# A change to a kernel

A Trainium2 kernel in raw Bass. Each change is traced through the code before it is run; then its result is given, and at the end why.

## The inputs

From the reference program:

~~~python
D_MODEL = 1024
BATCH = 1
SEQ = 256
DEPTH = 2
HEAD_DIM = 64
N_Q_HEADS = 8
N_KV_HEADS = 2
GQA_GROUP = N_Q_HEADS // N_KV_HEADS
WINDOW = 128
ROPE_THETA = 10000.0
RET_HEADS = 4
RET_QK_DIM = 128
RET_V_DIM = 2 * RET_QK_DIM
RET_CHUNK = 128
RET_THETA = 10000.0
D_FF = 4 * D_MODEL
EPS = 1e-6
ATT_Q = N_Q_HEADS * HEAD_DIM
ATT_KV = N_KV_HEADS * HEAD_DIM
RET_QK = RET_HEADS * RET_QK_DIM
RET_V = RET_HEADS * RET_V_DIM
SPLIT_SIZES = (ATT_Q, ATT_KV, ATT_KV, RET_QK, RET_QK, RET_V, RET_V, D_MODEL, D_MODEL)
W_IN = sum(SPLIT_SIZES)
SPLIT_POINTS = tuple(int(v) for v in np.cumsum(SPLIT_SIZES)[:-1])
ATT_WIDTH = D_MODEL // 2
HEAD_DIM_2 = 128
ATT_HEADS = ATT_WIDTH // HEAD_DIM_2
ROT_DIM = HEAD_DIM_2 // 4
ROPE_THETA_2 = 500000.0
MOBA_BLOCK = 256
MOBA_TOPK = 3
Q_CHUNK = 128
POOL_WIDTH = D_MODEL // 2
POOL_WINDOWS = (2, 4, 8, 16)
POOL_GROUPS = len(POOL_WINDOWS)
POOL_GROUP_W = POOL_WIDTH // POOL_GROUPS
EVEN_IN = 4 * ATT_WIDTH + 2 * POOL_WIDTH
S5_STATE = 64
def setup_inputs(seed=0):
    out = dict(first_inputs(seed))
    for name, value in second_inputs(seed + 1).items():
        if name != "x":
            out[name + "_2"] = value
    return out
def setup_inputs(seed=0):
    import zlib
    import numpy as np
    out = dict(_drawn_inputs(seed))
    spreads = {}
    factors = {'o_lam_re_2': 8.0,
     'o_b_re_2': 2.979,
     'o_b_im_2': 3.315,
     'o_c_re_2': 2.919,
     'o_c_im_2': 3.127,
     'o_glu_b_2': 8.0,
     'o_ln_b_2': 8.0}
    for name, (base, spread) in spreads.items():
        noise = np.random.default_rng([zlib.crc32(name.encode()), seed]).standard_normal(out[name].shape)
        drawn = base * np.exp(spread * noise) if base else spread * noise
        out[name] = jnp.asarray(drawn.astype(out[name].dtype))
    for name, factor in factors.items():
        out[name] = (out[name] * factor).astype(out[name].dtype)
    return out
~~~

## The kernel

This version passes the check below. Parts that the changes do not touch are left out, as marked.

~~~python
from contextlib import ExitStack
import concourse.bass as bass
import numpy as np
from concourse import mybir
F32 = mybir.dt.float32
F32R = mybir.dt.float32r
ALU = mybir.AluOpType
ACT = mybir.ActivationFunctionType
AX_X = mybir.AxisListType.X
P = 128
D = 1024
SEQ = 256
DEPTH = 2
T = SEQ // P
KD = D // P
COLS = 512
KP = 4
EPS = 1e-6
FF = 4 * D
F_GROUPS = FF // COLS
HEAD = 64
# ... lines 22 to 24 left out
RET_HEADS = 4
RET_QK = 128
RET_V = 256
# ... lines 28 to 30 left out
POOL_PAD = 16
S5_STATE = 64
S5_IN = 16
S5_TILES = 16
CONV_K = 31
HALF = 4
# ... lines 37 to 40 left out
RQ, RK, AQ, AKV, RV0, RV1, RG0, RG1, GA0, GA1, GB0, GB1 = range(12)
# ... lines 42 to 46 left out
PIECE_O = PIECE_B + 4
# ... lines 48 to 53 stand in the diff
USE_O = USE_YB + 2
USE_UP = USE_O + 2
USES = USE_UP + F_GROUPS
E_PIECE = DEPTH * PIECES
E_OUT_PIECE = E_PIECE + 12
O_PIECE = E_OUT_PIECE + 4
GLU_PIECE = O_PIECE + 10
PW_PIECE = GLU_PIECE + 2
O_OUT_PIECE = PW_PIECE + 1
ALL_PIECES = O_OUT_PIECE + 4
E_USE = DEPTH * USES
E_OUT_USE = E_USE + 6
O_USE = E_OUT_USE + 2
GLU_USE = O_USE + 5
PW_USE = GLU_USE + 2
# ... lines 69 to 74 stand in the diff
V_MIX, V_MLP, V_PRE, V_LRE, V_LIM, V_PSC, V_D, V_GLUB, V_LNG, V_LNB, V_ROWS = (
    0, 16, 32, 48, 64, 80, 84, 88, 96, 100, 104)
def shape_constants():
# ... lines 78 to 84 stand in the diff
    ang = pos[:, None] * (f(10000.0) ** (-np.arange(half, dtype=f) / f(half)))[None]
    tabs["att_cos"], tabs["att_sin"] = by_tile(np.cos(ang)), by_tile(np.sin(ang))
    theta = (f(1.0) / (f(10000.0) ** np.linspace(0.0, 1.0, RET_QK // 2, dtype=f))).astype(f)
    ang = pos[:, None] * np.repeat(theta, 2)[None]
# ... lines 89 to 97 stand in the diff
    tabs["window"] = np.concatenate([causal, before, causal], axis=1)
    tabs["causal"] = np.concatenate([causal, np.zeros((P, P)), causal], axis=1)
# ... lines 100 to 103 left out
    tabs["pool_first"] = np.broadcast_to(
        np.concatenate([1.0 / np.minimum(first + 1, w) for w in POOL_WINDOWS])[None], (P, 4 * POOL_PAD))
# ... lines 106 to 112 stand in the diff
        at += a.shape[1]
    return np.ascontiguousarray(np.concatenate(list(tabs.values()), axis=1), dtype=f), where
def build_program(nc, ins, consts, where, out):
    ctx = ExitStack()
    with ctx:
        def sb(name, shape, dt=F32):
            return ctx.enter_context(nc.sbuf_tensor(name, shape, dt))
        def sem(name):
            return ctx.enter_context(nc.semaphore(name))
        const = sb("const", [P, consts.shape[1]])
        def tab(name):
# ... lines 124 to 129 stand in the diff
        x = sb("x_sb", [P, T, D])
        h = sb("h_sb", [P, T, D])
        hT_hi = sb("hT_hi", [P, KD, SEQ], F32R)
        hT_lo = sb("hT_lo", [P, KD, SEQ], F32R)
# ... lines 134 to 141 left out
        rows = sb("rows", [P, P])
        conv_rows = sb("conv_rows", [P, P])
        dt_rows = sb("dt_rows", [S5_TILES, 2, S5_STATE])
        log_dt = sb("log_dt", [S5_TILES, 2])
        vec = sb("vec", [P, V_ROWS])
# ... lines 147 to 155 stand in the diff
        top = sb("top", [P, 2, T])
# ... lines 157 to 166 left out
        s5_small = sb("s5_small", [P, 16, S5_TILES])
        ln_stat = sb("ln_stat", [P, T, 6])
# ... lines 169 to 178 stand in the diff
            if len(shape) == 3:
                return v.rearrange("p (a b c) -> p a b c", a=shape[0], b=shape[1])
            return v
        z_ret = area(0, T, 2 * RET_HEADS * RET_QK)
        z_att = area(2048, T, 768)
        z_rv = area(3584, T, D)
        z_rg = area(5632, T, D)
        z_ga = area(7680, T, D)
        z_gb = area(9728, T, D)
# ... lines 188 to 195 left out
        rk_zeta = area(17920, RET_HEADS * RET_QK)
# ... lines 197 to 204 stand in the diff
        g_final = area(12288, D)
        PW = POOL_PAD + SEQ
# ... lines 207 to 238 left out
        cat_tmp = area(13312, KD, SEQ)
        bank = ctx.enter_context(nc.psum_tensor("bank", [P, 8, 512], F32))
# ... lines 241 to 247 stand in the diff
        gfinal_landed = sem("gfinal_landed")
        poolw_landed = sem("poolw_landed")
        gpost_landed = [sem(f"gpost_landed{i}") for i in range(DEPTH)]
        s5_landed = sem("s5_landed")
        x_landed = [sem(f"x_landed{t}") for t in range(T)]
        raw_landed = [sem(f"raw_landed{i}") for i in range(RAW_RING)]
        hi_ready = sem("hi_ready")
        lo_ready = sem("lo_ready")
        piece_used = sem("piece_used")
        out0_done = sem("out0_done")
        out_free = [sem(f"out_free{i}") for i in range(2)]
        dt_spread = sem("dt_spread")
        vec_turned = sem("vec_turned")
        vec_ready = sem("vec_ready")
# ... lines 262 to 267 stand in the diff
        turned_lo = sem("turned_lo")
# ... lines 269 to 279 left out
        tanh_ready = sem("tanh_ready")
# ... lines 281 to 298 left out
        ret_scale = sem("ret_scale")
        r_ready = sem("r_ready")
        m_ready = sem("m_ready")
# ... lines 302 to 304 left out
        x_mlp = sem("x_mlp")
# ... lines 306 to 363 left out
            def link(self, ins):
                self.mark(ins)
                self.settle()
# ... lines 367 to 438 left out
        def _(sp):
            for t in range(T):
# ... lines 441 to 446 stand in the diff
                sp.dma_start(raw[:, slot, :, 0:piece.shape[2]], piece).then_inc(raw_landed[slot], 16)
                n[0] += 1
            for l in range(DEPTH):
# ... lines 450 to 454 left out
                for w in ("w_b", "w_out"):
                    for c in range(2):
                        for half in range(2):
# ... lines 458 to 464 stand in the diff
                        for b, w in enumerate(("o_c_re_2", "o_c_im_2")):
                            sp.dma_start(c_in[:, b, :, :], ins[w][0].rearrange("(j g) o p -> (g o) j p", g=8)).then_inc(s5_landed, 16)
# ... lines 467 to 495 left out
            sp.dma_start(g_post[1], ins["post_norm_g_2"][1].partition_broadcast(P)).then_inc(gpost_landed[1], 16)
            for t in range(T):
                sp.wait_ge(x_final, t + 1)
                sp.dma_start(out[0, t * P:(t + 1) * P, :], x[:, t, :]).then_inc(stored, 16)
            sp.wait_ge(stored, 16 * T)
        @block.tensor
# ... lines 502 to 522 stand in the diff
                                pe.wait_ge(turned_lo, 4 * turn + k // 2 + 1)
                            at = slice(t * P, (t + 1) * P)
# ... lines 525 to 527 left out
                        if t == 0 and i == pieces - 1:
# ... lines 529 to 540 stand in the diff
                                pe.wait_ge(turned_lo, 4 * turn + k // 2 + 1)
                            at = slice(j * P, (j + 1) * P)
# ... lines 543 to 546 left out
                            last.then_inc(out0_done, 1)
# ... lines 548 to 572 stand in the diff
                        for j in (2 * i, 2 * i + 1):
# ... lines 574 to 668 left out
            def mlp_down(l, f):
                pe.wait_ge(up_lo, 2 * (l * F_GROUPS + f + 1))
                for c in range(2):
# ... lines 672 to 674 left out
                    for t in range(T):
                        for j in range(HALF):
                            k = (f % 2) * HALF + j
                            at = slice(t * P, (t + 1) * P)
                            last = three(ACC[t][c], uT_hi[:, k, at], uT_lo[:, k, at], w_hi[:, s, j, :], w_lo[:, s, j, :],
# ... lines 680 to 686 stand in the diff
                    window(l, g)
# ... lines 688 to 709 stand in the diff
            for i in range(4):
                for j in (2 * i, 2 * i + 1):
                    for t in range(T):
                        c = (j % 2) * SEQ + t * P
                        src = (zq, zk)[j // ATT2_HEADS][:, t, (j % ATT2_HEADS) * P:(j % ATT2_HEADS + 1) * P]
# ... lines 715 to 756 left out
            for b in range(2):
                for j in range(HALF):
# ... lines 759 to 765 stand in the diff
            def drive(j):
                if j == 0:
                    for t in range(2):
                        pe.wait_ge(out_free[t], O_USE + SU + 1)
# ... lines 770 to 818 left out
        def _(act):
            order = Order(act, act_order)
            copy = ACT.Copy
            def split(p):
# ... lines 823 to 825 left out
                act.wait_ge(raw_landed[p % RAW_RING], 16 * (p // RAW_RING + 1))
                if p >= SPLIT_RING:
                    act.wait_ge(piece_used, p - SPLIT_RING + 1)
# ... lines 829 to 844 stand in the diff
                    if gain is None:
                        last = act.activation(hT_hi[:, 2 * i:2 * i + 2, :].rearrange("p k t -> p (k t)"), TURN[i], copy, scale=scale)
                    else:
                        for k in (2 * i, 2 * i + 1):
# ... lines 849 to 860 stand in the diff
            vector_rows(V_LIM, ins["o_lam_im_2"].rearrange("a g p -> (a g p)"))
# ... lines 862 to 866 left out
            act.dma_start(conv_rows[0:CONV_K * HALF, :],
                          ins["o_dw_2"].rearrange("a k (j c) -> (a k j) c", c=P)).then_inc(rows_landed, 16)
            act.dma_start(sink[:, :, :].rearrange("p l h -> p (l h)"),
                          ins["sinks"].rearrange("l h -> (l h)").partition_broadcast(P)).then_inc(sink_landed, 16)
# ... lines 871 to 885 stand in the diff
                        act.activation(rqT[:, 2 * i:2 * i + 2, :].rearrange("p h t -> p (h t)"), TURN[i], copy)\
                           .then_inc(rqT_ready, 1)
                if g == 4:
                    act.wait_ge(att_turned, 3 * l + 1)
                    act.activation(aqT[:, 0:2, :].rearrange("p i t -> p (i t)"), bank[:, 2, :], copy).then_inc(aqT_first, 1)
# ... lines 891 to 915 left out
                if g in (9, 10):
                    t = g - 9
                    act.wait_ge(ret_done, 2 * l + t + 1)
                    for hd in range(RET_HEADS):
                        src = bank[:, ((6, 7), (2, 5))[t][hd // 2], (hd % 2) * RET_V:(hd % 2 + 1) * RET_V]
                        last = act.activation(h[:, t, hd * RET_V:(hd + 1) * RET_V], src, ACT.Square,
                                              accum_out=ret_ss[:, t, hd:hd + 1])
# ... lines 923 to 946 stand in the diff
                    m = 2 * (l * F_GROUPS + f) + b
# ... lines 948 to 957 left out
            for l in range(DEPTH):
# ... lines 959 to 971 left out
                for c in range(2):
                    step(p + PIECE_O + 2 * c)
# ... lines 974 to 980 stand in the diff
                    step(p + UP_PIECE[f] + 1)
# ... lines 982 to 988 left out
                        mlp_square(l, f + 2)
# ... lines 990 to 1000 stand in the diff
            act.wait_ge(s5_decay_in, 1)
            act.activation(s5_small[:, 2, :], s5_small[:, 0, :], ACT.Exp).then_inc(s5_decay, 1)
            act.wait_ge(s5_angles, 1)
            act.activation(s5_sin[:, :, :].rearrange("p s t -> p (s t)"), s5_sin[:, :, :].rearrange("p s t -> p (s t)"),
                           ACT.Sin, scale=TWO_PI).then_inc(s5_tables, 1)
# ... lines 1006 to 1032 left out
            for hd in range(2):
                act.wait_ge(probs2_turned, hd + 1)
                act.activation(probs2T[:, hd, :], TURN[hd][:, 0:384], copy).then_inc(probs2T_act, 1)
            step(p + 11)
            evacuate(E_USE + 5, lambda t: gate_b[:, 2 * t:2 * t + 2, :], ACT.Silu)
            def cat_upper(ready, count, dst, src):
                act.wait_ge(ready, count)
                act.activation(dst, src, copy).then_inc(cat_hi, 1)
# ... lines 1041 to 1063 stand in the diff
            act.activation(c_mat[:, 0, :, :].rearrange("p j c -> p (j c)"), bank[:, 6, :], copy).then_inc(s5_mats, 1)
            act.activation(c_mat[:, 1, :, :].rearrange("p j c -> p (j c)"), bank[:, 6, :], copy, scale=-1.0).then_inc(s5_mats, 1)
            act.activation(c_mat[:, 2, :, :].rearrange("p j c -> p (j c)"), bank[:, 7, :], copy, scale=-1.0).then_inc(s5_mats, 1)
# ... lines 1067 to 1102 left out
            for b in range(2):
# ... lines 1104 to 1109 left out
                act.activation(hT_hi[:, HALF + 2 * b:HALF + 2 * b + 2, :], conv_act[:, 2 * b:2 * b + 2, :], copy).then_inc(cat_hi, 1)
            for i in range(4):
# ... lines 1112 to 1118 stand in the diff
            def split(p):
# ... lines 1120 to 1124 left out
                dve.tensor_tensor(w_lo[:, s, :, 0:n], raw[:, p % RAW_RING, :, 0:n], w_hi[:, s, :, 0:n].bitcast(F32),
# ... lines 1126 to 1140 stand in the diff
                    for k in (2 * i, 2 * i + 1):
                        last = dve.scalar_tensor_tensor(
                            out=hT_lo[:, k, :], in0=TURN[i][:, (k % 2) * SEQ:(k % 2 + 1) * SEQ],
                            scalar=scale if gain is None else vec[:, gain + k:gain + k + 1],
                            in1=hT_hi[:, k, :].bitcast(F32), op0=ALU.mult, op1=ALU.subtract)
                    last.then_inc(turned_lo, 1)
# ... lines 1147 to 1158 stand in the diff
                if n:
# ... lines 1160 to 1182 left out
            def retention_out(l, t):
                dve.wait_ge(ret_sq, 2 * l + t + 1)
                dve.tensor_scalar(ret_ms[:, t, :], ret_ss[:, t, :], 4.0 / RET_V, 4.0 * EPS, ALU.mult, ALU.add).then_inc(ret_mean, 1)
                dve.wait_ge(ret_scale, 2 * l + t + 1)
                for hd in range(RET_HEADS):
                    at = slice(hd * RET_V, (hd + 1) * RET_V)
                    src = bank[:, ((6, 7), (2, 5))[t][hd // 2], (hd % 2) * RET_V:(hd % 2 + 1) * RET_V]
                    last = dve.scalar_tensor_tensor(out=h[:, t, at], in0=src, scalar=ret_rstd[:, t, hd:hd + 1],
                                                    in1=z_rg[:, t, at], op0=ALU.mult, op1=ALU.mult)
# ... lines 1192 to 1197 stand in the diff
                        dve.wait_ge(ret_turned, 4 * l + i + 1)
# ... lines 1199 to 1239 left out
                       .then_inc(up_lo, 1)
# ... lines 1241 to 1246 stand in the diff
                    step(p + 2 * g + 1)
                    if g in (RG0, RG1):
                        for t in range(T):
                            dve.wait_ge(tanh_ready, 4 * l + 2 * (g - RG0) + t + 1)
                            dve.scalar_tensor_tensor(out=z_rg[:, t, (g - RG0) * COLS:(g - RG0 + 1) * COLS], in0=rg_tanh[:, t, :],
                                                     scalar=1.0, in1=OUT[t], op0=ALU.add, op1=ALU.mult).then_inc(out_free[t], 1)
# ... lines 1253 to 1266 left out
                for c in range(2):
                    step(p + PIECE_O + 2 * c)
                    step(p + PIECE_O + 2 * c + 1)
                    for t in range(T):
# ... lines 1271 to 1278 stand in the diff
                    mlp_square(l, f)
# ... lines 1280 to 1286 left out
                for c in range(2):
# ... lines 1288 to 1300 stand in the diff
            turn_lo(4 * DEPTH, gain=V_PRE)
            def rotate_second(g, t):
                dve.wait_ge(out_free[t], E_USE + g + 1)
                half = ROT2 // 2
# ... lines 1305 to 1374 left out
                                  gate_a[:, 2 * b:2 * b + 2, :].rearrange("p k t -> p (k t)"), ALU.mult).then_inc(cat_tmp_ready, 1)
# ... lines 1376 to 1386 stand in the diff
                step(E_OUT_PIECE + i)
# ... lines 1388 to 1496 left out
        def _(pool):
            order = Order(pool, pool_order)
            def inverse_root(dst, src, n, done):
# ... lines 1500 to 1511 stand in the diff
                order.mark(pool.tensor_tensor(s[1], lam_im, s5_dt[:, :], ALU.mult))
                order.mark(pool.tensor_tensor(s[5], lam_re, lam_re, ALU.mult))
                order.link(pool.tensor_tensor(s[13], lam_im, lam_im, ALU.mult))
                pool.tensor_tensor(s[6], s[5], s[13], ALU.add).then_inc(s5_den, 1)
# ... lines 1516 to 1551 left out
            def state_space_matrices():
# ... lines 1553 to 1575 left out
                for b in range(2):
                    for g in range(2):
                        pool.tensor_scalar(b_pad[:, b, :, g * S5_IN:(g + 1) * S5_IN], b_bar[:, 2 * b, :, :],
# ... lines 1579 to 1586 stand in the diff
                zeta = tab("zeta").unsqueeze(2).broadcast_to([P, RET_HEADS, RET_QK])
# ... lines 1588 to 1592 left out
                pool.tensor_tensor(rqT_xi[:, :, :], rqT[:, :, P:SEQ], tab("xi").rearrange("p (h i) -> p h i", h=RET_HEADS),
# ... lines 1594 to 1600 stand in the diff
                row_scale(2 * l + 2)
# ... lines 1602 to 1614 left out
    arrays, ins = {}, {}
# ... lines 1616 to 1618 left out
        ins[name] = nc.dram_tensor(f"in_{name}", a.shape, mybir.dt.from_np(a.dtype), kind="ExternalInput").ap()
    tables, where = shape_constants()
    arrays["shape_tables"] = tables
    consts = nc.dram_tensor("shape_tables", tables.shape, F32, kind="ExternalInput").ap()
# ... lines 1623 to 1626 left out
~~~

## The check

Each version is built for the chip and then run in the instruction-level simulator with its race detector on. The run must end, and the outputs must be finite and agree with the reference within bounds. A version can fail by a data race, a semaphore race, a deadlock, NaN or inf, wrong values, a read of memory that it has not written, or a refusal by the build. The simulator fills memory that was never written with NaN and refuses most reads of bytes that still belong to an earlier tile.

## Change 1, to the kernel above

~~~diff
--- before.py
+++ after.py
@@ -48,6 +48,7 @@
 PIECE_MLP = PIECE_O + 4
 UP_PIECE = [PIECE_MLP] + [PIECE_MLP + 4 * f - 2 for f in range(1, F_GROUPS)]
 DOWN_PIECE = [PIECE_MLP + 4 + 4 * f for f in range(F_GROUPS - 1)] + [PIECE_MLP + 4 * F_GROUPS - 2]
+ARENA = 19968
 PIECES = PIECE_MLP + 4 * F_GROUPS
 USE_YA = W_IN_GROUPS
 USE_YB = USE_YA + 2
@@ -69,6 +70,7 @@
 O_OUT_USE = PW_USE + 1
 CA, CB, SU, GC, GD = range(5)
 O_START = (1024, 1536, 0, 512, 2048)
+NORMS = 2 * DEPTH + 5
 RAW_RING = 2
 SPLIT_RING = 3
 AHEAD = 2
@@ -78,7 +80,7 @@
     f = np.float32
     part = np.arange(P)
     pos = np.arange(SEQ, dtype=f)
-    tabs = {"ident": np.eye(P, dtype=f)}
+    tabs = {"ident": np.eye(P, dtype=f), "minus_half": np.full((P, 4), -0.5)}
     def by_tile(a):
         return np.concatenate([a[t * P:(t + 1) * P] for t in range(T)], axis=1)
     half = HEAD // 2
@@ -89,9 +91,10 @@
     tabs["ret_cos"], tabs["ret_sin"] = by_tile(np.cos(ang)), by_tile(np.sin(ang))
     log_g = np.log(1.0 - 2.0 ** (-5.0 - np.arange(RET_HEADS)))
     rel = part[None, :] - part[:, None]
+    key_scale = RET_QK ** -0.5
     tabs["decay"] = np.concatenate(
-        [np.where(rel >= 0, np.exp(g * np.maximum(rel, 0)), 0.0) for g in log_g], axis=1)
-    tabs["zeta"] = np.exp(log_g[None] * (P - 1.0 - part)[:, None])
+        [np.where(rel >= 0, np.exp(g * np.maximum(rel, 0)), 0.0) for g in log_g], axis=1) * key_scale
+    tabs["zeta"] = np.exp(log_g[None] * (P - 1.0 - part)[:, None]) * key_scale
     tabs["xi"] = np.broadcast_to(np.exp(log_g[:, None] * (part + 1.0)[None]).reshape(1, -1), (P, RET_HEADS * P))
     causal = np.where(part[None, :] <= part[:, None], 0.0, NEG)
     before = np.where(part[None, :] > part[:, None], 0.0, NEG)
@@ -106,7 +109,6 @@
     tabs["time"] = np.broadcast_to(pos[None], (P, SEQ))
     tabs["odd_group_row"] = np.stack([(part // S5_IN) % 2 == g for g in range(2)], axis=1)
     tabs["odd_group_state"] = np.stack([part // S5_STATE == g for g in range(2)], axis=1)
-    tabs["minus_half"] = np.full((P, 4), -0.5)
     at, where = 0, {}
     for name, a in tabs.items():
         where[name] = (at, at + a.shape[1])
@@ -124,6 +126,7 @@
             a, b = where[name]
             return const[:, a:b]
         ident = tab("ident")
+        FIRST_TABLES = where["minus_half"][1]
         raw = sb("raw", [P, RAW_RING, KP, COLS])
         w_hi = sb("w_hi", [P, SPLIT_RING, KP, COLS], F32R)
         w_lo = sb("w_lo", [P, SPLIT_RING, KP, COLS], F32R)
@@ -147,9 +150,11 @@
         conv_w = sb("conv_w", [P, CONV_K, HALF])
         s5_dt = sb("s5_dt", [P, S5_TILES])
         sink = sb("sink", [P, DEPTH, Q_HEADS])
-        ssq = sb("ssq", [P, T, 2])
-        mean = sb("mean", [P, T])
-        rstd = sb("rstd", [P, T])
+        ssq = sb("ssq", [P, NORMS, T, 2])
+        mean = sb("mean", [P, NORMS, T])
+        rstd = sb("rstd", [P, NORMS, T])
+        half_rstd = sb("half_rstd", [P, DEPTH, T])
+        rstd2 = sb("rstd2", [P, DEPTH, T])
         ret_ss = sb("ret_ss", [P, T, RET_HEADS])
         ret_ms = sb("ret_ms", [P, T, RET_HEADS])
         ret_rstd = sb("ret_rstd", [P, T, RET_HEADS])
@@ -169,10 +174,10 @@
         ln_mv = sb("ln_mv", [P, T, 2])
         ln_var = sb("ln_var", [P, T])
         ln_rstd = sb("ln_rstd", [P, T])
-        arena = sb("arena", [P, 20480])
+        arena = sb("arena", [P, ARENA])
         def area(start, *shape):
             n = int(np.prod(shape))
-            assert start + n <= 20480, (start, shape)
+            assert start + n <= ARENA, (start, shape)
             v = arena[:, start:start + n]
             if len(shape) == 2:
                 return v.rearrange("p (a b) -> p a b", a=shape[0])
@@ -197,8 +202,8 @@
         probs = area(18432, 2, 384)
         probsT = area(19200, 2, 384)
         rg_tanh = z_ga[:, :, 0:512]
-        relu_buf = area(18432, 2, 512)
-        sq_buf = area(19456, 2, 512)
+        relu_buf = area(16384, 2, 512)
+        sq_buf = area(17408, 2, 512)
         s5_cos = area(0, S5_TILES, SEQ)
         s5_sin = area(4096, S5_TILES, SEQ)
         s5_tmp = area(8192, S5_TILES, SEQ)
@@ -241,7 +246,9 @@
         OUT = [bank[:, 0, :], bank[:, 1, :]]
         TURN = [bank[:, i, :] for i in (3, 4, 6, 7)]
         ACC = [[bank[:, 2, :], bank[:, 3, :]], [bank[:, 4, :], bank[:, 5, :]]]
+        ident_landed = sem("ident_landed")
         const_landed = sem("const_landed")
+        mix_landed = sem("mix_landed")
         rows_landed = sem("rows_landed")
         ldt_landed = sem("ldt_landed")
         sink_landed = sem("sink_landed")
@@ -262,6 +269,7 @@
         sq_done = sem("sq_done")
         mean_ready = sem("mean_ready")
         rstd_ready = sem("rstd_ready")
+        half_ready = sem("half_ready")
         h_ready = sem("h_ready")
         turned = sem("turned")
         turned_hi = sem("turned_hi")
@@ -441,6 +449,8 @@
                 sp.dma_start(x[:, t, :], ins["x"][0, t * P:(t + 1) * P, :]).then_inc(x_landed[t], 16)
             n = [0]
             def load(piece):
+                if n[0] == RAW_RING:
+                    sp.dma_start(const[:, FIRST_TABLES:], consts[:, FIRST_TABLES:]).then_inc(const_landed, 16)
                 slot = n[0] % RAW_RING
                 if n[0] >= RAW_RING:
                     sp.wait_ge(lo_ready, n[0] - RAW_RING + 1)
@@ -458,7 +468,8 @@
                             load(square_piece(ins[w][l], c, half))
                 for f in range(-2, F_GROUPS):
                     if l == DEPTH - 1 and f == 0:
-                        sp.wait_ge(h_ready, 4 * DEPTH)
+                        for t in range(T):
+                            sp.wait_ge(out_free[t], l * USES + USE_UP)
                         sp.dma_start(g_final, ins["g_final"].partition_broadcast(P)).then_inc(gfinal_landed, 16)
                         for b, w in enumerate(("o_b_re_2", "o_b_im_2")):
                             sp.dma_start(b_in[:, b, :, :], ins[w][0].rearrange("(s g) p i -> (g p) s i", g=2)).then_inc(s5_landed, 16)
@@ -502,21 +513,21 @@
         def _(pe):
             def piece_ready(p):
                 pe.wait_ge(lo_ready, p + 1)
-            def out_ready(n):
-                for t in range(2):
-                    if n > 0:
-                        pe.wait_ge(out_free[t], n)
+            def out_ready(n, t):
+                if n > 0:
+                    pe.wait_ge(out_free[t], n)
             def three(dst, a_hi, a_lo, b_hi, b_lo, start, stop, shared=False):
                 pe.matmul(dst, a_hi, b_hi, start=start, stop=False, skip_group_check=shared)
                 pe.matmul(dst, a_hi, b_lo, start=False, stop=False, skip_group_check=shared)
                 return pe.matmul(dst, a_lo, b_hi, start=False, stop=stop, skip_group_check=shared)
             def tokens_out(n, p0, pieces, in_hi, in_lo, width=COLS, turn=None):
-                out_ready(n)
                 for i in range(pieces):
                     p = p0 + i
                     piece_ready(p)
                     s = p % SPLIT_RING
                     for t in range(T):
+                        if i == 0:
+                            out_ready(n, t)
                         for kk in range(KP):
                             k = i * KP + kk
                             if turn is not None and t == 0 and k % 2 == 0:
@@ -529,12 +540,13 @@
                             last.then_inc(out0_done, 1)
                     last.then_inc(piece_used, 1)
             def features_out(n, p0, pieces, in_hi, in_lo, turn=None, after=None):
-                out_ready(n)
                 for i in range(pieces):
                     p = p0 + i
                     piece_ready(p)
                     s = p % SPLIT_RING
                     for j in range(HALF):
+                        if i == 0 and j % 2 == 0:
+                            out_ready(n, j // 2)
                         for kk in range(KP):
                             k = i * KP + kk
                             if turn is not None and j == 0 and k % 2 == 0:
@@ -548,25 +560,33 @@
                     last.then_inc(piece_used, 1)
                     if after is not None:
                         after(i)
-            def turn_rows(ready, need):
+            def turn_rows(src, ready, need):
                 for i in range(4):
-                    pe.wait_ge(ready, need(i))
                     for k in (2 * i, 2 * i + 1):
                         for t in range(T):
+                            if k % 2 == 0:
+                                pe.wait_ge(ready(t), need(t, i))
                             c = (k % 2) * SEQ + t * P
-                            last = pe.transpose(TURN[i][:, c:c + P], h[:, t, k * P:(k + 1) * P], ident)
+                            last = pe.transpose(TURN[i][:, c:c + P], src[:, t, k * P:(k + 1) * P], ident)
                     last.then_inc(turned, 1)
-            pe.wait_ge(const_landed, 16)
-            pe.wait_ge(rows_landed, 16 * 11)
-            pe.transpose(TURN[0][:, 0:V_ROWS], rows[0:V_ROWS, :], ident[0:V_ROWS, 0:V_ROWS]).then_inc(vec_turned, 1)
-            pe.transpose(TURN[1][:, 0:CONV_K * HALF], conv_rows[0:CONV_K * HALF, :],
-                         ident[0:CONV_K * HALF, 0:CONV_K * HALF]).then_inc(vec_turned, 1)
-            pe.wait_ge(dt_spread, 1)
-            pe.transpose(TURN[2][:, 0:S5_TILES], dt_rows[:, :, :].rearrange("s g p -> s (g p)"),
-                         ident[0:S5_TILES, 0:S5_TILES]).then_inc(vec_turned, 1)
-            pe.wait_ge(vec_ready, 3)
+            pe.wait_ge(ident_landed, 16)
+            pe.wait_ge(mix_landed, 16)
+            pe.transpose(bank[:, 5, 0:V_MLP], rows[0:V_MLP, :], ident[0:V_MLP, 0:V_MLP]).then_inc(vec_turned, 1)
+            def turn_vectors():
+                pe.wait_ge(rows_landed, 16 * 10)
+                pe.wait_ge(vec_ready, 1)
+                pe.transpose(bank[:, 5, 0:V_ROWS], rows[0:V_ROWS, :], ident[0:V_ROWS, 0:V_ROWS]).then_inc(vec_turned, 1)
+                pe.transpose(bank[:, 2, 0:CONV_K * HALF], conv_rows[0:CONV_K * HALF, :],
+                             ident[0:CONV_K * HALF, 0:CONV_K * HALF]).then_inc(vec_turned, 1)
+                pe.wait_ge(dt_spread, 1)
+                pe.transpose(bank[:, 4, 0:S5_TILES], dt_rows[:, :, :].rearrange("s g p -> s (g p)"),
+                             ident[0:S5_TILES, 0:S5_TILES]).then_inc(vec_turned, 1)
             def window(l, g):
+                if l == 0 and g == 1:
+                    turn_vectors()
                 if g == 3:
+                    if l == 0:
+                        pe.wait_ge(vec_ready, 4)
                     for t in range(T):
                         pe.wait_ge(rot_done[t], l + 1)
                     for i in range(4):
@@ -680,7 +700,10 @@
                                          start=(f == 0 and j == 0), stop=(f == F_GROUPS - 1 and j == HALF - 1))
                     last.then_inc(piece_used, 1)
             for l in range(DEPTH):
-                turn_rows(h_ready, lambda i: 4 * l + 2)
+                if l == 0:
+                    turn_rows(x, lambda t: x_landed[t], lambda t, i: 16)
+                else:
+                    turn_rows(x, lambda t: x_mlp, lambda t, i: 4 * (l - 1) + 2 * (i // 2) + t + 1)
                 for g in range(W_IN_GROUPS):
                     tokens_out(l * USES + g, l * PIECES + 2 * g, 2, hT_hi, hT_lo,
                                width=AKV_WIDTH if g == AKV else COLS, turn=4 * l if g == 0 else None)
@@ -688,22 +711,22 @@
                 pe.wait_ge(oT_lo, PAIRS * (l + 1))
                 for c in range(2):
                     tokens_out(l * USES + USE_YA + c, l * PIECES + PIECE_A + c, 1, uT_hi, uT_lo)
-                turn_rows(r_ready, lambda i: 2 * l + 2)
+                turn_rows(h, lambda t: r_ready, lambda t, i: 2 * l + t + 1)
                 for c in range(2):
                     tokens_out(l * USES + USE_YB + c, l * PIECES + PIECE_B + 2 * c, 2, hT_hi, hT_lo,
                                turn=4 * l + 1 if c == 0 else None)
-                turn_rows(m_ready, lambda i: 4 * l + 2 * (i // 2) + 2)
+                turn_rows(h, lambda t: m_ready, lambda t, i: 4 * l + 2 * (i // 2) + t + 1)
                 for c in range(2):
                     tokens_out(l * USES + USE_O + c, l * PIECES + PIECE_O + 2 * c, 2, hT_hi, hT_lo,
                                turn=4 * l + 2 if c == 0 else None)
-                turn_rows(h_ready, lambda i: 4 * l + 4)
+                turn_rows(x, lambda t: out_free[t], lambda t, i: l * USES + USE_O + i // 2 + 1)
                 mlp_up(l, 0)
                 mlp_up(l, 1)
                 for f in range(F_GROUPS):
                     mlp_down(l, f)
                     if f + 2 < F_GROUPS:
                         mlp_up(l, f + 2)
-            turn_rows(h_ready, lambda i: 4 * DEPTH + 2)
+            turn_rows(h, lambda t: h_ready, lambda t, i: t + 1)
             for g in range(3):
                 tokens_out(E_USE + g, E_PIECE + 2 * g, 2, hT_hi, hT_lo, turn=4 * DEPTH if g == 0 else None)
             pe.wait_ge(rope2_done, 2 * T)
@@ -759,7 +782,7 @@
                     last = pe.transpose(bank[:, 6 + b, j * P:(j + 1) * P], c_pad[:, b, j, :], ident)
                 last.then_inc(s5_turned, 1)
             pe.wait_ge(s5_mats, 5)
-            turn_rows(h_ready, lambda i: 4 * DEPTH + 4)
+            turn_rows(h, lambda t: h_ready, lambda t, i: T + t + 1)
             features_out(O_USE + CA, O_PIECE + 2 * CA, 2, hT_hi, hT_lo, turn=4 * DEPTH + 1)
             features_out(O_USE + CB, O_PIECE + 2 * CB, 2, hT_hi, hT_lo)
             features_out(O_USE + SU, O_PIECE + 2 * SU, 2, hT_hi, hT_lo)
@@ -829,16 +852,16 @@
                 act.activation(w_hi[:, p % SPLIT_RING, :, 0:n], raw[:, p % RAW_RING, :, 0:n], copy).then_inc(hi_ready, 1)
             def step(p):
                 split(p + AHEAD)
-            def evacuate(n, dst, func=copy, scale=1.0):
+            def evacuate(n, dst, func=copy, scale=None):
                 for t in range(2):
                     whole(act, n, t)
                     d = dst(t)
                     act.activation(d, OUT[t][:, 0:int(np.prod(d.shape[1:]))] if len(d.shape) == 2 else
                                    OUT[t].rearrange("p (a b) -> p a b", b=d.shape[2]),
-                                   func, scale=scale).then_inc(out_free[t], 1)
-            def squares(t, c):
+                                   func, scale=1.0 if scale is None else scale(t)).then_inc(out_free[t], 1)
+            def squares(n, t, c):
                 act.activation(h[:, t, c * COLS:(c + 1) * COLS], x[:, t, c * COLS:(c + 1) * COLS], ACT.Square,
-                               accum_out=ssq[:, t, c:c + 1]).then_inc(sq_done, 1)
+                               accum_out=ssq[:, n, t, c:c + 1]).then_inc(sq_done, 1)
             def turn_hi(ph, gain=None, scale=1.0):
                 for i in range(4):
                     act.wait_ge(turned, 4 * ph + i + 1)
@@ -849,12 +872,12 @@
                             last = act.activation(hT_hi[:, k, :], TURN[i][:, (k % 2) * SEQ:(k % 2 + 1) * SEQ], copy,
                                                   scale=vec[:, gain + k:gain + k + 1])
                     last.then_inc(turned_hi, 1)
-            act.dma_start(const[:, :], consts).then_inc(const_landed, 16)
+            act.dma_start(const[:, 0:FIRST_TABLES], consts[:, 0:FIRST_TABLES]).then_inc(ident_landed, 16)
+            act.dma_start(rows[V_MIX:V_MLP, :], ins["g_mix"].rearrange("l (r c) -> (l r) c", c=P)).then_inc(mix_landed, 16)
             act.dma_start(log_dt[:, :], ins["o_log_dt_2"].rearrange("a (s g) -> (a s) g", g=2)).then_inc(ldt_landed, 16)
             def vector_rows(at, v):
                 v = v.rearrange("(r c) -> r c", c=P)
                 act.dma_start(rows[at:at + v.shape[0], :], v).then_inc(rows_landed, 16)
-            vector_rows(V_MIX, ins["g_mix"].rearrange("l d -> (l d)"))
             vector_rows(V_MLP, ins["g_mlp"].rearrange("l d -> (l d)"))
             vector_rows(V_PRE, ins["pre_norm_g_2"].rearrange("l d -> (l d)"))
             vector_rows(V_LRE, ins["o_lam_re_2"].rearrange("a g p -> (a g p)"))
@@ -871,15 +894,21 @@
             for t in range(T):
                 act.wait_ge(x_landed[t], 16)
                 for c in range(2):
-                    squares(t, c)
+                    squares(0, t, c)
             split(0)
             split(1)
-            act.wait_ge(vec_turned, 3)
-            act.activation(vec[:, :], TURN[0][:, 0:V_ROWS], copy).then_inc(vec_ready, 1)
-            act.activation(conv_w[:, :, :].rearrange("p k j -> p (k j)"), TURN[1][:, 0:CONV_K * HALF], copy).then_inc(vec_ready, 1)
-            act.activation(s5_dt[:, :], TURN[2][:, 0:S5_TILES], ACT.Exp).then_inc(vec_ready, 1)
-            act.wait_ge(vec_ready, 3)
+            act.wait_ge(vec_turned, 1)
+            act.activation(vec[:, 0:V_MLP], bank[:, 5, 0:V_MLP], copy).then_inc(vec_ready, 1)
+            act.wait_ge(vec_ready, 1)
+            def vectors_turned():
+                act.wait_ge(vec_turned, 4)
+                act.activation(vec[:, V_MLP:], bank[:, 5, V_MLP:V_ROWS], copy).then_inc(vec_ready, 1)
+                act.activation(conv_w[:, :, :].rearrange("p k j -> p (k j)"), bank[:, 2, 0:CONV_K * HALF], copy).then_inc(vec_ready, 1)
+                act.activation(s5_dt[:, :], bank[:, 4, 0:S5_TILES], ACT.Exp).then_inc(vec_ready, 1)
+                act.wait_ge(vec_ready, 4)
             def window(l, g):
+                if l == 0 and g == 1:
+                    vectors_turned()
                 if g == 3:
                     for i in range(2):
                         act.wait_ge(ret_turned, 4 * l + i + 1)
@@ -923,24 +952,30 @@
                     last.then_inc(ret_sq, 1)
             def group_out(l, g):
                 n = l * USES + g
+                def full(t):
+                    return rstd[:, 2 * l, t:t + 1]
+                def half(t):
+                    return half_rstd[:, l, t:t + 1]
                 if g == RQ:
-                    evacuate(n, lambda t: z_ret[:, t, 0:512])
+                    act.wait_ge(rstd_ready, 2 * l + 1)
+                    act.wait_ge(half_ready, l + 1)
+                    evacuate(n, lambda t: z_ret[:, t, 0:512], scale=full)
                 elif g == RK:
-                    evacuate(n, lambda t: z_ret[:, t, 512:1024], scale=float(RET_QK) ** -0.5)
+                    evacuate(n, lambda t: z_ret[:, t, 512:1024], scale=full)
                 elif g == AQ:
-                    evacuate(n, lambda t: z_att[:, t, 0:512])
+                    evacuate(n, lambda t: z_att[:, t, 0:512], scale=full)
                 elif g == AKV:
-                    evacuate(n, lambda t: z_att[:, t, 512:768])
+                    evacuate(n, lambda t: z_att[:, t, 512:768], scale=full)
                 elif g in (RV0, RV1):
-                    evacuate(n, lambda t: z_rv[:, t, (g - RV0) * COLS:(g - RV0 + 1) * COLS])
+                    evacuate(n, lambda t: z_rv[:, t, (g - RV0) * COLS:(g - RV0 + 1) * COLS], scale=full)
                 elif g in (RG0, RG1):
                     for t in range(T):
                         whole(act, n, t)
-                        act.activation(rg_tanh[:, t, :], OUT[t], ACT.Tanh, scale=0.5).then_inc(tanh_ready, 1)
+                        act.activation(rg_tanh[:, t, :], OUT[t], ACT.Tanh, scale=half(t)).then_inc(tanh_ready, 1)
                 elif g in (GA0, GA1):
-                    evacuate(n, lambda t: z_ga[:, t, (g - GA0) * COLS:(g - GA0 + 1) * COLS], ACT.Tanh, scale=0.5)
+                    evacuate(n, lambda t: z_ga[:, t, (g - GA0) * COLS:(g - GA0 + 1) * COLS], ACT.Tanh, scale=half)
                 else:
-                    evacuate(n, lambda t: z_gb[:, t, (g - GB0) * COLS:(g - GB0 + 1) * COLS], ACT.Tanh, scale=0.5)
+                    evacuate(n, lambda t: z_gb[:, t, (g - GB0) * COLS:(g - GB0 + 1) * COLS], ACT.Tanh, scale=half)
             def mlp_square(l, f):
                 n = l * USES + USE_UP + f
                 for b in range(2):
@@ -974,7 +1009,7 @@
                     step(p + PIECE_O + 2 * c + 1)
                     for t in range(T):
                         act.wait_ge(out_free[t], l * USES + USE_O + c + 1)
-                        squares(t, c)
+                        squares(2 * l + 1, t, c)
                 turn_hi(4 * l + 3, gain=V_MLP + KD * l)
                 for f in range(2):
                     step(p + UP_PIECE[f])
@@ -990,11 +1025,11 @@
                 for c in range(2):
                     for t in range(T):
                         act.wait_ge(x_mlp, 4 * l + 2 * c + t + 1)
-                        squares(t, c)
+                        squares(2 * l + 2, t, c)
             for t in range(T):
                 act.wait_ge(final_scaled, t + 1)
                 for c in range(2):
-                    squares(t, c)
+                    squares(2 * DEPTH + 1, t, c)
             turn_hi(4 * DEPTH, gain=V_PRE)
             p = E_PIECE
             step(p)
@@ -1041,23 +1076,23 @@
             for i in (2, 3, 0, 1):
                 cat_upper(cat_tmp_ready, {2: 1, 3: 2, 0: 3, 1: 4}[i], uT_hi[:, 2 * i:2 * i + 2, :], mix_tmp[:, 2 * i:2 * i + 2, :])
             sq_n = [0]
-            def post_norm_in(n, piece):
+            def post_norm_in(norm, n, piece):
                 for c in range(2):
                     step(piece + 2 * c)
                     step(piece + 2 * c + 1)
                     for t in range(T):
                         whole(act, n + c, t)
                         at = slice(c * COLS, (c + 1) * COLS)
-                        act.activation(h[:, t, at], OUT[t], ACT.Square, accum_out=ssq[:, t, c:c + 1]).then_inc(sq_done, 1)
+                        act.activation(h[:, t, at], OUT[t], ACT.Square, accum_out=ssq[:, norm, t, c:c + 1]).then_inc(sq_done, 1)
                         sq_n[0] += 1
                         act.wait_ge(sq_done, sq_n[0])
                         act.activation(h[:, t, at], OUT[t], copy).then_inc(out_free[t], 1)
             sq_n[0] = 4 * (2 * DEPTH + 2)
-            post_norm_in(E_OUT_USE, E_OUT_PIECE)
+            post_norm_in(2 * DEPTH + 2, E_OUT_USE, E_OUT_PIECE)
             for t in range(T):
                 act.wait_ge(post_ready, t + 1)
                 for c in range(2):
-                    squares(t, c)
+                    squares(2 * DEPTH + 3, t, c)
             act.wait_ge(s5_turned, 4)
             act.activation(b_mat[:, 0, :, :].rearrange("p j c -> p (j c)"), bank[:, 2, :], copy).then_inc(s5_mats, 1)
             act.activation(b_mat[:, 1, :, :].rearrange("p j c -> p (j c)"), bank[:, 5, :], copy).then_inc(s5_mats, 1)
@@ -1112,7 +1147,7 @@
                 ready, count = (cat_tmp_ready, 4 + i + 1) if i < 2 else (out_free[i - 2], PW_USE + 1)
                 cat_upper(ready, count, uT_hi[:, 2 * i:2 * i + 2, :], cat_tmp[:, 2 * i:2 * i + 2, :])
             sq_n[0] = 4 * (2 * DEPTH + 4)
-            post_norm_in(O_OUT_USE, O_OUT_PIECE)
+            post_norm_in(2 * DEPTH + 4, O_OUT_USE, O_OUT_PIECE)
         @block.vector
         def _(dve):
             order = Order(dve, dve_order)
@@ -1126,15 +1161,15 @@
                                   ALU.subtract).then_inc(lo_ready, 1)
             def step(p):
                 split(p + AHEAD)
-            def row_scale(n):
+            def row_mean(n):
                 dve.wait_ge(sq_done, 4 * n + 4)
-                order.link(dve.tensor_tensor(mean[:, :], ssq[:, :, 0], ssq[:, :, 1], ALU.add))
-                dve.tensor_scalar(mean[:, :], mean[:, :], 1.0 / D, EPS, ALU.mult, ALU.add).then_inc(mean_ready, 1)
+                order.link(dve.tensor_tensor(mean[:, n, :], ssq[:, n, :, 0], ssq[:, n, :, 1], ALU.add))
+                dve.tensor_scalar(mean[:, n, :], mean[:, n, :], 1.0 / D, EPS, ALU.mult, ALU.add).then_inc(mean_ready, 1)
+            def norm(n):
+                row_mean(n)
                 dve.wait_ge(rstd_ready, n + 1)
-            def norm(n):
-                row_scale(n)
                 for t in range(T):
-                    dve.tensor_scalar(h[:, t, :], x[:, t, :], rstd[:, t:t + 1], None, ALU.mult).then_inc(h_ready, 1)
+                    dve.tensor_scalar(h[:, t, :], x[:, t, :], rstd[:, n, t:t + 1], None, ALU.mult).then_inc(h_ready, 1)
             def turn_lo(ph, gain=None, scale=1.0):
                 for i in range(4):
                     dve.wait_ge(turned_hi, 4 * ph + i + 1)
@@ -1147,12 +1182,10 @@
             dve.wait_ge(ldt_landed, 16)
             dve.tensor_copy(dt_rows[:, :, :], log_dt[:, :].unsqueeze(2).broadcast_to([S5_TILES, 2, S5_STATE]))\
                .then_inc(dt_spread, 1)
-            norm(0)
+            row_mean(0)
             split(0)
             split(1)
-            dve.wait_ge(vec_ready, 3)
-            dve.wait_ge(const_landed, 16)
-            dve.wait_ge(sink_landed, 16)
+            dve.wait_ge(vec_ready, 1)
             def softmax(l, i):
                 n = l * PAIRS + i
                 dve.wait_ge(scores_done, n + 1)
@@ -1192,6 +1225,9 @@
                 last.then_inc(r_ready, 1)
             def window(l, g):
                 if g == 1:
+                    dve.wait_ge(const_landed, 16)
+                    dve.wait_ge(sink_landed, 16)
+                    dve.wait_ge(vec_ready, 4)
                     rotate_pairs(dve, order, l, 0, z_ga)
                 if g == 3:
                     for i in range(2, 4):
@@ -1241,6 +1277,10 @@
             for l in range(DEPTH):
                 p = l * PIECES
                 turn_lo(4 * l, gain=V_MIX + KD * l)
+                if l:
+                    row_mean(2 * l)
+                dve.wait_ge(rstd_ready, 2 * l + 1)
+                dve.tensor_scalar(half_rstd[:, l, :], rstd[:, 2 * l, :], 0.5, None, ALU.mult).then_inc(half_ready, 1)
                 for g in range(W_IN_GROUPS):
                     step(p + 2 * g)
                     window(l, g - 1)
@@ -1271,8 +1311,10 @@
                         whole(dve, l * USES + USE_O + c, t)
                         at = slice(c * COLS, (c + 1) * COLS)
                         dve.tensor_tensor(x[:, t, at], OUT[t], x[:, t, at], ALU.add).then_inc(out_free[t], 1)
-                norm(2 * l + 1)
                 turn_lo(4 * l + 3, gain=V_MLP + KD * l)
+                row_mean(2 * l + 1)
+                dve.wait_ge(mean_ready, 2 * l + 2)
+                order.link(dve.reciprocal(rstd2[:, l, :], mean[:, 2 * l + 1, :]))
                 for f in range(2):
                     step(p + UP_PIECE[f])
                     step(p + UP_PIECE[f] + 1)
@@ -1288,13 +1330,13 @@
                     dve.wait_ge(piece_used, p + DOWN_PIECE[F_GROUPS - 1] + c + 1)
                     for t in range(T):
                         at = slice(c * COLS, (c + 1) * COLS)
-                        dve.tensor_tensor(x[:, t, at], ACC[t][c], x[:, t, at], ALU.add).then_inc(x_mlp, 1)
-                if l + 1 < DEPTH:
-                    norm(2 * l + 2)
+                        dve.scalar_tensor_tensor(out=x[:, t, at], in0=ACC[t][c], scalar=rstd2[:, l, t:t + 1], in1=x[:, t, at],
+                                                 op0=ALU.mult, op1=ALU.add).then_inc(x_mlp, 1)
             dve.wait_ge(gfinal_landed, 16)
-            row_scale(2 * DEPTH)
+            row_mean(2 * DEPTH)
+            dve.wait_ge(rstd_ready, 2 * DEPTH + 1)
             for t in range(T):
-                dve.scalar_tensor_tensor(out=x[:, t, :], in0=x[:, t, :], scalar=rstd[:, t:t + 1], in1=g_final,
+                dve.scalar_tensor_tensor(out=x[:, t, :], in0=x[:, t, :], scalar=rstd[:, 2 * DEPTH, t:t + 1], in1=g_final,
                                          op0=ALU.mult, op1=ALU.mult).then_inc(final_scaled, 1)
             dve.memset(pool_in[:, :, 0:POOL_PAD], 0.0).then_inc(pool_zero, 1)
             norm(2 * DEPTH + 1)
@@ -1376,11 +1418,12 @@
             for n, i in enumerate((2, 3, 0, 1)):
                 cat_lower(n + 1, uT_lo[:, 2 * i:2 * i + 2, :], uT_hi[:, 2 * i:2 * i + 2, :], mix_tmp[:, 2 * i:2 * i + 2, :])
             def post_norm(n, i, use, ready):
-                row_scale(n)
+                row_mean(n)
+                dve.wait_ge(rstd_ready, n + 1)
                 dve.wait_ge(gpost_landed[i], 16)
                 for t in range(T):
                     dve.wait_ge(out_free[t], use + 2)
-                    order.link(dve.scalar_tensor_tensor(out=h[:, t, :], in0=h[:, t, :], scalar=rstd[:, t:t + 1],
+                    order.link(dve.scalar_tensor_tensor(out=h[:, t, :], in0=h[:, t, :], scalar=rstd[:, n, t:t + 1],
                                                         in1=g_post[i], op0=ALU.mult, op1=ALU.mult))
                     dve.tensor_tensor(x[:, t, :], x[:, t, :], h[:, t, :], ALU.add).then_inc(ready, 1)
             for i in range(4):
@@ -1500,12 +1543,12 @@
                 pool.tensor_tensor(dst, src, tab("minus_half")[:, 0:n], ALU.pow).then_inc(done, 1)
             def row_scale(n):
                 pool.wait_ge(mean_ready, n + 1)
-                inverse_root(rstd[:, :], mean[:, :], T, rstd_ready)
+                inverse_root(rstd[:, n, :], mean[:, n, :], T, rstd_ready)
             def turns_left(v):
                 order.link(pool.tensor_scalar(s5_tmp, v, ROUND, -ROUND, ALU.add, ALU.add))
                 order.link(pool.tensor_tensor(v, v, s5_tmp, ALU.subtract))
             def state_space_angles():
-                pool.wait_ge(h_ready, 4 * DEPTH)
+                pool.wait_ge(out_free[1], (DEPTH - 1) * USES + USE_UP)
                 lam_re, lam_im = vec[:, V_LRE:V_LRE + S5_TILES], vec[:, V_LIM:V_LIM + S5_TILES]
                 s = [s5_small[:, i, :] for i in range(16)]
                 pool.tensor_tensor(s[0], lam_re, s5_dt[:, :], ALU.mult).then_inc(s5_decay_in, 1)
@@ -1579,8 +1622,10 @@
                                            tab("odd_group_state")[:, g:g + 1], None, ALU.mult).then_inc(s5_padded, 1)
                         pool.tensor_scalar(c_pad[:, b, :, g * S5_STATE:(g + 1) * S5_STATE], c_in[:, b, :, :],
                                            tab("odd_group_row")[:, g:g + 1], None, ALU.mult).then_inc(s5_padded, 1)
+            pool.wait_ge(ident_landed, 16)
+            row_scale(0)
             pool.wait_ge(const_landed, 16)
-            row_scale(0)
+            pool.wait_ge(vec_ready, 4)
             for l in range(DEPTH):
                 rotate_pairs(pool, order, l, 1, z_gb)
                 pool.wait_ge(rot_done[0], l + 1)
@@ -1594,7 +1639,9 @@
                                    ALU.mult).then_inc(rqxi_ready, 1)
                 for t in range(T):
                     pool.wait_ge(ret_mean, 2 * l + t + 1)
-                    inverse_root(ret_rstd[:, t, :], ret_ms[:, t, :], RET_HEADS, ret_scale)
+                    order.link(pool.tensor_tensor(ret_rstd[:, t, :], ret_ms[:, t, :], tab("minus_half")[:, 0:RET_HEADS], ALU.pow))
+                    pool.tensor_scalar(ret_rstd[:, t, :], ret_rstd[:, t, :], rstd[:, 2 * l, t:t + 1], None, ALU.mult)\
+                        .then_inc(ret_scale, 1)
                 row_scale(2 * l + 1)
                 if l == DEPTH - 1:
                     state_space_angles()
~~~

### Trace

1. The hunks, in order.
- `ARENA = 19968` replaces 20480. `NORMS` = 9 gives `ssq`, `mean` and `rstd` a slot per norm; `half_rstd` and `rstd2` are new.
- Tables: `minus_half` moves next to `ident`; `decay` and `zeta` take on `key_scale`. The table DMA splits at `FIRST_TABLES`.
- Arena: `relu_buf` moves to 16384 and `sq_buf` to 17408.
- Semaphores: `ident_landed`, `mix_landed` and `half_ready` are new.
- SP: the late table load, and `out_free` waits before `g_final`.
- PE: `out_ready` per t; `turn_rows(src, ready, need)` reads x directly for the mix and MLP norms; the vector transposes go to banks 5, 2 and 4.
- ACT: `evacuate` takes a per-token scale; `squares` takes a norm index; the vector copies split.
- DVE: `row_mean`; `half_rstd`; `rstd2` scales the MLP output; two `norm` calls vanish.
- Pool: `rstd` by slot, `ret_rstd` times `rstd`, and changed start and angle waits.

2. Tables and startup. ACT loads `const[:, 0:FIRST_TABLES]`, which covers `ident` and `minus_half`. PE waits `ident_landed` before any transpose, and Pool waits it before `row_scale(0)`. SP loads the rest when `n[0] == RAW_RING`, ahead of the third piece's wait. DVE waits `const_landed` in window g == 1, and Pool before the layer loop. Row loads counted by `rows_landed` drop by one, 11 to 10, because `g_mix` has its own semaphore. Every first read has a writer.

3. Vector transposes. Bank 5 takes rows 0:16, then ACT copies them and increments `vec_ready` to 1. `turn_vectors` waits `vec_ready` 1 before rewriting bank 5. Does bank 4, which is `TURN[1]`, still hold phase 0 data? The call comes after group 0, whose `tokens_out` waited `turned_lo` for all four i, so both readers are done. `vec_turned` reaches 1 + 3 = 4 and `vec_ready` reaches 4, matching the waits. Closed.

4. Norm counts. `row_mean(n)` runs for n = 0, 1, 2, 3, 4 and so on up to 8, each waiting `sq_done` at 4n+4. Layer 1 calls `row_mean(2)` after `turn_lo(4)`; ACT issued `squares(2, ...)` at the end of layer 0, before `turn_hi(4)`. Pool's order is row_scale 0, 1, 2, 3, 4. `rstd_ready` at 2l+1 therefore means slot 2l is written. No cycle appears.

5. Algebra. Q, K, V and the attention groups leave with scale r. The tanh takes 0.5·r. `z_rg` keeps an unscaled `OUT[t]`, and Pool multiplies `ret_rstd` by `rstd[:, 2 * l, t:t + 1]`, which restores r. The first Pool instruction is linked before the second reads its result. The key scale sits in `decay` (within a chunk) and in `zeta` (across chunks), one each. In the MLP, relu(r·u)² = r²·relu(u)² for r > 0, and `rstd2` = 1/mean = r². The `mean_ready` wait at 2l+2 precedes the reciprocal. The values agree on paper.

6. Operands. `scale=full` gives a [P, 1] fp32 AP in SBUF, and the Trainium skill (ScalarE: Activation LUTs) allows per-partition pointer scales. `scalar_tensor_tensor` with `in0=ACC[t][c]` has one PSUM tensor and x in SBUF, which VectorE may take. Legal.

7. Arena. `relu_buf` and `sq_buf` cover 16384 to 18432, inside 19968. `probsT` ends at 19200 + 768 = 19968, exactly the bound. Other areas in 16384 to 18432, except `rk_zeta`, are in left-out lines, so live overlap there cannot be settled from the printed code. `rk_zeta` serves retention, long before the MLP.

8. MLP-norm `turn_rows`. `need` is `l * USES + USE_O + i // 2 + 1` on `out_free[t]`. For i = 0, 1 this is the c = 0 residual add, for i = 2, 3 the c = 1 add. Columns k = 0..3 are c = 0. `TURN` banks 3, 4, 6, 7 were last read for phase 4l+2, whose `turned_lo` PE waited on in the O projection. Closed.

9. Mix-norm `turn_rows` for layer 1: `turn_rows(x, lambda t: x_mlp, lambda t, i: 4 * (l - 1) + 2 * (i // 2) + t + 1)`. For i = 0 the waits are `x_mlp` ≥ 1 (t = 0) and ≥ 2 (t = 1); for i = 2 they are 3 and 4. DVE increments in the order c = 0: t0 → 1, t1 → 2; c = 1: t0 → 3, t1 → 4. The reads of x are correctly covered: columns 0:512 at counts 1 and 2, columns 512:1024 at 3 and 4.

10. Are the destination banks free at those counts? `TURN = [bank[:, i, :] for i in (3, 4, 6, 7)]` makes `TURN[0]` bank 3. `ACC = [[bank[:, 2, :], bank[:, 3, :]], [bank[:, 4, :], bank[:, 5, :]]]` makes `ACC[0][1]` bank 3 as well. DVE reads bank 2 for count 1, bank 4 for count 2, bank 3 for count 3 and bank 5 for count 4. The first transpose of layer 1 writes `TURN[0][:, 0:128]`, bank 3, after only `x_mlp` ≥ 1. The unread layer 0 sum for t = 0, c = 1 is still there.

11. Could something else hold PE back? After the last `mlp_down(0, 7)` there is no `mlp_up`, since 9 < 8 is false, and the next PE code is this `turn_rows`. Its whole body is printed: one wait on `ready(t)`, then the transpose. DVE's c = 1 read waits `piece_used` at `p + DOWN_PIECE[F_GROUPS - 1] + c + 1`, which is incremented by PE's last c = 1 matmul. That orders the read after the accumulation but not before the transpose. The c = 0 adds can finish while PE is still in c = 1, so the `x_mlp` waits of 1 and 2 are already met when PE arrives. PE then writes bank 3 just as DVE is released to read it.

12. The removed ordering is visible. Formerly the wait was `h_ready` ≥ 4l+2, incremented by `norm(2 * l)`, which DVE ran after all four adds, so banks 2 to 5 had been drained. Bank 4 stays safe now: `TURN[1]` is written after `x_mlp` ≥ 2 was met in i = 0. Bank 3 alone lacks its count of 3. The Trainium skill (PSUM) says a TensorE write and a VectorE read on one bank and quadrant at once are a collision, and that chip arbitration does not help.

13. Remaining places. The final `turn_rows(h, h_ready)` uses 1, 2 and then T + t + 1 = 3, 4; with `norm` now called only twice, these match, and DVE has passed every `x_mlp` add first. `state_space_angles` waits `out_free[1]` at the end of the O adds, which follows the last z reads in DVE order. SP waits both `out_free` semaphores there.

14. Weighing. The startup, norm slots and algebra hold; the arena overlap remains unseen. The firm fault is at the layer 0 to layer 1 boundary: PE overwrites bank 3 while nothing orders DVE's read of `ACC[0][1]` before it. Wrong values could follow, but the unordered PSUM accesses are met first, so a data race is the forecast.

Verdict before the run: it fails with a data race (chance of passing: 4 in 100).

### Result

The version failed with a data race.

~~~text
PsumBankConflict: PSUM bank conflict (core 0): DVE READ(bank) and the earlier PE WRITE(bank) both use PSUM bank 3, partitions 0-31, and nothing orders them: the earlier instruction is PE instruction #2153 and engine DVE is only synchronized with PE instructions through #2152.
Prior Instruction I-2780 :  PE Matmult wait:S[x_mlp]>=1 out=[dt.float32@bank_set+1536:[[4096, 128], [1, 128]]] in=[dt.float32@const_set:[[2956, 128], [1, 128]], dt.float32@x_sb_set:[[2048, 128], [1, 128]]] start_tensor_calc=True stop_tensor_calc=True is_transpose=True tile_size=(128, 128) tile_position=(0, 0) 
Current Instruction I-8448 : DVE TensorScalarPtr wait:S[piece_used]>=66 out=[dt.float32@x_sb_set+512:[[2048, 128], [1, 512]]] in=[dt.float32@bank_set+1536:[[4096, 128], [1, 512]], dt.float32@rstd2_set:[[4, 128], [1, 1]], dt.float32@x_sb_set+512:[[2048, 128], [1, 512]]] op0=AluOpType.mult reverse0=False op1=AluOpType.add reverse1=False apply_transpose=False is_tensor_scalar_addr=False is_scalar_tensor_tensor=True is_tensor_tensor_scan=False negate_second_output=False  update:S[x_mlp]++1
~~~

## Trying a fix

Steps 10 to 12 already found this: PE I-2780, waiting only for `x_mlp` >= 1, writes bank 3 through `TURN[0]`, while DVE I-8448, released by `piece_used` >= 66, reads `ACC[0][1]` there. The first transpose has to wait for that add, the layer's third `x_mlp` count.

~~~diff
--- before.py
+++ after.py
@@ -704,5 +704,5 @@
                     turn_rows(x, lambda t: x_landed[t], lambda t, i: 16)
                 else:
-                    turn_rows(x, lambda t: x_mlp, lambda t, i: 4 * (l - 1) + 2 * (i // 2) + t + 1)
+                    turn_rows(x, lambda t: x_mlp, lambda t, i: 4 * (l - 1) + max(3, 2 * (i // 2) + t + 1))
                 for g in range(W_IN_GROUPS):
                     tokens_out(l * USES + g, l * PIECES + 2 * g, 2, hT_hi, hT_lo,
~~~

The first transpose now follows counts 1 to 3, so banks 2, 4 and 3 have been read; the fourth count still comes at i = 2, t = 1, which covers bank 5. DVE's adds need only `piece_used` from matmuls already issued, so no cycle arises. The other printed `turn_rows` calls find their banks drained. The remaining risk is a second fault in left-out lines, above all the overlap of the moved `relu_buf` and `sq_buf`. Chance of passing: 80 in 100.

The patched version passed the check.

The run confirms that the raised count cures the race; the patched version was not run on a chip. The patch gives up an overlap: columns 0:512 of x can no longer be turned at counts 1 and 2. Mending the bank order instead, with bank 6 or 7 first and bank 3 only at i = 2 or 3, could keep it. "The other printed `turn_rows` calls find their banks drained" leans partly on left-out readers, so it was partly a guess. The pass found no fault in the moved buffers, but tested no hunk alone.

## Why change 1 failed

The deciding rule comes from the message and the Trainium skill's PSUM page: two engines may not touch one bank and quadrant unordered. Before the change the `h_ready` wait protected these lines, because its increments came after all four adds.

A chip could be harmed too: that page states that a TensorE write and a VectorE read there at the same time raise `PSUM_COLLISION` and that a colliding read mostly gets wrong data, and here the unread sum can also be overwritten (not run).

The trace in hindsight. The forecast was right, and steps 10 and 11 decided it.

Step 1 is false in "two `norm` calls vanish": three call sites go, `norm(0)`, `norm(2 * l + 1)` and `norm(2 * l + 2)`. The finding does not depend on it.

Step 7 left the arena overlap open because areas are left out, and step 13's second use of `h_ready` rests on a left-out `norm` call. The failing run does not settle these; the patched version keeps those lines and passes the check.

To carry over. When a change starts PE earlier by replacing a late wait with per-column waits on the source, check the same waits against the last reader of each PSUM bank that PE then writes, under every alias of that bank.
